# A change to a kernel

A Trainium2 kernel in raw Bass. Each change is traced through the code before it is run; then its result is given, and at the end why.

## The inputs

From the reference program:

~~~python
D_MODEL = 1024
BATCH = 1
SEQ = 256
DEPTH = 1
DEC_BATCH = 8
DEC_SEQ = 8
PAST_LEN = 2048
PAGE_SIZE = 128
MIX_WIDTH = D_MODEL
POOL_WIDTH = MIX_WIDTH // 2
POOL_WINDOWS = (2, 4, 8, 16)
POOL_GROUPS = len(POOL_WINDOWS)
POOL_GROUP_DIM = POOL_WIDTH // POOL_GROUPS
POOL_MAX = max(POOL_WINDOWS)
DN_WIDTH = MIX_WIDTH - POOL_WIDTH
DN_HEAD_DIM = 128
DN_HEADS = DN_WIDTH // DN_HEAD_DIM
CONV_W = 4
DN_CHUNK = 64
IN_WIDTH = POOL_WIDTH + 4 * DN_WIDTH + 2 * DN_HEADS
N_EXPERTS = 32
TOP_K = 4
D_FF = D_MODEL
SWIGLU_LIMIT = 7.0
SWIGLU_ALPHA = 1.702
MOE_BLOCK = 128
PLE_DIM = 256
NORM_EPS = 1e-6
kernel_name = "hybrid_pool_gdn_moe_ple_step"
~~~

The reference program's inputs, by name, type and shape:

~~~text
x_prompt: float32 [1, 256, 1024]
x_sample: float32 [8, 8, 1024]
state_pool: float32 [1, 8, 15, 512]
state_conv: float32 [1, 8, 3, 1536]
state_ssm: float32 [1, 8, 4, 128, 128]
p_prompt: float32 [1, 1, 256, 256]
p_sample: float32 [1, 8, 8, 256]
ln_mix: float32 [1, 1024]
w_in: float32 [1, 1024, 2568]
pool_w: float32 [1, 4, 128, 128]
pool_scale: float32 [1, 512]
conv_w: float32 [1, 4, 1536]
a_log: float32 [1, 4]
dt_bias: float32 [1, 4]
dn_norm: float32 [1, 128]
w_out: float32 [1, 1024, 1024]
ln_moe: float32 [1, 1024]
router_w: float32 [1, 1024, 32]
router_b: float32 [1, 32]
w_gate: float32 [1, 32, 1024, 1024]
b_gate: float32 [1, 32, 1024]
w_up: float32 [1, 32, 1024, 1024]
b_up: float32 [1, 32, 1024]
w_down: float32 [1, 32, 1024, 1024]
b_down: float32 [1, 32, 1024]
ln_ple: float32 [1, 1024]
w_ple_gate: float32 [1, 1024, 1024]
w_ple: float32 [1, 256, 1024]
final_norm: float32 [1024]
~~~

## The kernel

This version passes the check below. Parts that the changes do not touch are left out, as marked.

~~~python
from contextlib import ExitStack
import concourse.bass as bass
from concourse import mybir
F32 = mybir.dt.float32
I32 = mybir.dt.int32
BF16 = mybir.dt.bfloat16
ALU = mybir.AluOpType
ACT = mybir.ActivationFunctionType
AX_X = mybir.AxisListType.X
P = 128
D_MODEL = 1024
KT = D_MODEL // P
SEQ = 256
DB, DS = 8, 8
NSAMP = DB * DS
T = SEQ + NSAMP
TILES = [(0, P), (P, P), (SEQ, NSAMP)]
NT = len(TILES)
POOL_W = 512
WINDOWS = (2, 4, 8, 16)
PG = len(WINDOWS)
PH = max(WINDOWS) - 1
HEADS = 4
CONV = 4
CH = CONV - 1
QKV_T = 3 * HEADS
IN_W = POOL_W + 4 * HEADS * P + 2 * HEADS
NB_IN = 5
E = 32
TOPK = 4
FF = 1024
LIMIT = 7.0
ALPHA = 1.702
PLE = 256
EPS = 1e-6
CAP = 64
PAIRS = E // 2
TURNS = PAIRS // 2
MID = TURNS // 2
EPAD = E + 2
RING = 8
SLOT = 4096
CPM = 4
RPP = 4
CPP = 3 * CPM
NCH = PAIRS * CPP
TURN = 2 * CPP
UEW = (PH + SEQ) + DB * (PH + DS)
QEW = (CH + SEQ) + DB * (CH + DS)
LEVELS = 7
OV_MAX = (T * TOPK - 1) // CAP
WIDE = 96
OV_CHUNKS = 6
OV_USES = 10
ROOT_D = D_MODEL ** -0.5
IN_ORDER = [2, 1, 3, 0, 4]
VU = [12, 13, 14, 15, 0, 1, 2, 3]
NORMED = [4, 5, 6, 7, 0, 1, 2, 3]
ORDER = [0, 2, 1]
def chain(eng, own):
    counts = {}
    def step(ins, s=None, value=None):
        s = own if s is None else s
        counts[s.name] = counts.get(s.name, 0) + 1
        ins.then_inc(s, 1)
        eng.wait_ge(s, counts[s.name] if value is None else value)
    return step
def trunk_kernel(nc, d, o):
    with ExitStack() as ctx:
        def sb(name, shape, dt=F32):
            return ctx.enter_context(nc.sbuf_tensor(name, shape, dt))
        def sem(name):
            return ctx.enter_context(nc.semaphore(name))
        ring = sb("ring", [P, RING, SLOT])
        X = sb("x_resid", [P, NT * D_MODEL])
        H = sb("h_region", [P, QKV_T * T])
        HT = sb("ht_region", [P, KT * T])
        Q = sb("q_region", [P, QKV_T * QEW])
        U = sb("u_region", [P, PG * UEW])
        Z = sb("z_region", [P, 2 * D_MODEL])
# ... lines 81 to 108 left out
        PS = ctx.enter_context(nc.psum_tensor("ps", [P, 8, 512], F32))
        x3 = X[:, :].rearrange("p (t d) -> p t d", t=NT)
        h3 = H[:, 0:NT * D_MODEL].rearrange("p (t d) -> p t d", t=NT)
# ... lines 112 to 118 left out
        VEC = {"ln_mix": 0, "ln_moe": 8, "ln_ple": 16, "pool_scale": 24, "dn_norm": 28, "conv_w": 29}
        def vec(name, i=0, n=1):
            return vecs[:, VEC[name] + i:VEC[name] + i + n]
        ln_moe_rows = vecs[:, 77:85]
        def sm(at, *shape):
            n = 1
            for s in shape:
                n *= s
            v = small[:, at:at + n]
            return v.rearrange("p (a b) -> p a b", a=shape[0]) if len(shape) == 2 else v
# ... lines 129 to 149 left out
        def prompt_cols(v, c, hist):
            return v[:, c, hist:hist + SEQ]
        def sample_cols(v, c, hist, lo=None, n=DS):
            lo = hist if lo is None else lo
            base = hist + SEQ
            return v[:, c, base:base + DB * (hist + DS)].rearrange("p (b w) -> p b w", b=DB)[:, :, lo:lo + n]
        def quads(region, n):
            return [region[0:n, i * HEADS * n:(i + 1) * HEADS * n].rearrange("p (h t) -> p h t", h=HEADS)
                    for i in range(6)]
# ... lines 159 to 175 left out
        xg = HT[:, 0:1024]
        xgT = HT[:, 1024:2048].rearrange("p (k s) -> p k s", k=KT)
        ind = HT[0:3 * E, 2048:2176].bitcast(BF16).rearrange("p (b s) -> p b s", b=2)
        gbuf, ubuf, sbuf_, hidf = (Q[:, i * 1024:(i + 1) * 1024] for i in range(4))
        hidT = hidf.rearrange("p (k s) -> p k s", k=KT)
        ybuf = U[:, 0:1024]
        Ssel = U[:, 1024:1408].rearrange("p (t s) -> p t s", t=NT)
# ... lines 183 to 188 left out
        def rt(i):
            return Q[:, T + i * 96:T + 96 + i * 96].rearrange("p (t e) -> p t e", t=NT)
# ... lines 191 to 243 left out
        filled = [sem(f"filled{b}") for b in range(8)]
        drained = [sem(f"drained{b}") for b in range(8)]
# ... lines 246 to 258 left out
        VM = {n: i + 1 for i, n in enumerate(
# ... lines 260 to 264 left out
        AM = {n: i + 1 for i, n in enumerate(
# ... lines 266 to 287 left out
        hid_act = sem("hid_act")
# ... lines 289 to 294 left out
        uses, fills = {}, [0] * 8
        def use(name, bank):
            uses[name] = (bank, fills[bank])
            fills[bank] += 1
        rr = [0]
        def nxt(name, banks=range(8)):
            banks = list(banks)
            use(name, banks[rr[0] % len(banks)])
            rr[0] += 1
# ... lines 304 to 333 left out
                nxt("R2q")
        for n in ["v0", "v2", "S1", "o0", "kS1", "o2", "qS1", "oT0", "op00", "v1", "op01", "oT2", "o1", "S2", "oT1",
                  "ns0a", "ns0b", "ns1a", "ns1b", "op20", "op21", "ns2a", "ns2b", "ns3a", "ns3b", "rT00", "rT01",
                  "op10", "rT2", "lg0", "op11", "rT10", "lg2", "rkA", "rT11", "lg1"]:
            nxt(n)
        for n, b in (("xta", 6), ("xtb", 7), ("rkB", 4), ("sgt", 5)):
            use(n, b)
        base = list(fills)
        for b in (6, 7):
            fills[b] += 13 * TURNS
        for t in range(NT):
            for hf in range(2):
                use(f"sc{t}{hf}", 6 + hf)
        use("pT0", 0), use("pT1", 1)
        for n in ([f"pp{t}{hf}" for t in range(NT) for hf in range(2)]
                  + [f"tT{t}{hf}" for t in range(NT) for hf in range(2)]
                  + [f"pg{t}{hf}" for t in range(NT) for hf in range(2)]):
            nxt(n)
        def bank(name):
            return PS[:, uses[name][0], :]
        def product_of(prefix, t, hf):
            n = TILES[t][1]
            p0 = hf * n if n < P else 0
            return bank(f"{prefix}{t}{hf}")[p0:p0 + n, :]
        def can_fill(eng, name):
            b, k = uses[name]
            if k:
                eng.wait_ge(drained[b], k)
        def is_filled(eng, name):
            b, k = uses[name]
            eng.wait_ge(filled[b], k + 1)
        def is_drained(eng, name):
            b, k = uses[name]
            eng.wait_ge(drained[b], k + 1)
        def fsem(name):
            return filled[uses[name][0]]
        def dsem(name):
            return drained[uses[name][0]]
        chunk_src = {"g": d["w_gate"][0], "u": d["w_up"][0], "d": d["w_down"][0]}
        def load_chunk(eng, c, pair_experts, s):
            cc = c % CPP
            r = cc % CPM // 2 * RPP * P
            w = chunk_src["gud"[cc // CPM]][bass.ds(pair_experts[cc % 2], 1)]
            eng.dma_start(slot(c), w[:, r:r + RPP * P, :].rearrange("a (p k) f -> p (a k) f", p=P)).then_inc(s, 16)
        def slot(c):
            return ring[:, c % RING, :].rearrange("p (k f) -> p k f", k=RPP)
        def ov_chunk(e, c):
            w = chunk_src["gud"[c // 2]][bass.ds(e, 1)]
            r = (c % 2) * 4 * P
            return w[:, r:r + 4 * P, :].rearrange("a (p k) f -> p (a k) f", p=P)
        block = ctx.enter_context(nc.Block())
        @block.sync
        def _(sp):
# ... lines 387 to 394 left out
            sp.dma_start(vrows[r:r + CONV * QKV_T, :],
                         d["conv_w"][0].rearrange("j (c p) -> (j c) p", p=P)).then_inc(vecs_in, 16)
            sp.dma_start(lnrows, d["ln_moe"][0].rearrange("(c w) -> c w", w=RPP * P)).then_inc(vecs_in, 16)
            sp.dma_start(st_conv, d["state_conv"][0].rearrange("b r c -> (b r) c")).then_inc(hist_in, 16)
            sp.dma_start(st_pool, d["state_pool"][0].rearrange("b r c -> (b r) c")).then_inc(hist_in, 16)
# ... lines 400 to 435 left out
            load_chunk(sp, 6, (0, 1), chunk_in[6])
            def experts_of(pair):
                return [sp.value_load(order[0:1, bass.ds(pair * 2 + a_, 1)], min_val=0, max_val=E - 1) for a_ in range(2)]
            def pair_loads(turn, half):
                es = experts_of(turn * 2 + half)
                for c in range(CPP):
                    cc = half * CPP + c
                    sp.wait_ge(chunk_used, turn * TURN + cc + 1 - RING)
                    load_chunk(sp, cc, es, chunk_in[cc])
            def turn_loads(lo, hi):
                with sp.Fori(lo, hi - 1) as i:
                    pair_loads(i, 1)
                    pair_loads(i + 1, 0)
                pair_loads(hi - 1, 1)
# ... lines 450 to 456 left out
            def overflow_block(j):
                e = sp.value_load(ov_e[0:1, bass.ds(j, 1)], min_val=0, max_val=E - 1)
                for c in range(OV_CHUNKS):
                    sp.wait_ge(chunk_used, MID * TURN - RING + c + 1)
                    sp.wait_ge(ov_used, j * OV_CHUNKS + c + 1)
                    sp.dma_start(ring[:, c, :].rearrange("p (k f) -> p k f", k=RPP), ov_chunk(e, c)
                                 ).then_inc(ovch_in[c], 16)
# ... lines 464 to 468 left out
            for c in range(RING):
                sp.wait_ge(chunk_used, MID * TURN - RING + c + 1)
                if c < OV_CHUNKS:
                    sp.wait_ge(ov_used, n_ov * OV_CHUNKS + (c + 1))
                    sp.nop().then_inc(slot_back, 1)
                load_chunk(sp, c, es, chunk_in[c])
            for c in range(RING, CPP):
                sp.wait_ge(chunk_used, MID * TURN + c + 1 - RING)
                load_chunk(sp, c, es, chunk_in[c])
            turn_loads(MID, TURNS)
# ... lines 479 to 486 left out
            for t, (t0, n) in enumerate(TILES):
                sp.wait_ge(v_mark, VM[f"yout{t}"])
                dst = o[0][0, t0:t0 + n] if t < 2 else o[1].rearrange("b s d -> (b s) d")
                sp.dma_start(dst, h3[0:n, t, :]).then_inc(out_done, 16)
            sp.wait_ge(out_done, 16 * NT)
            sp.wait_ge(pool_stored, 16)
# ... lines 493 to 575 left out
        def _(act):
            step = chain(act, a_step)
            a = nc.scalar
            def copy(out, in_, name):
                is_filled(act, name)
                step(a.activation(out, in_, ACT.Copy), dsem(name), uses[name][1] + 1)
# ... lines 582 to 604 left out
            def silu_conv(c):
                act.wait_ge(acc_ready, convord[c] + 1)
                step(a.activation(ct[:, c, :], ct[:, c, :], ACT.Silu), ct_ready)
            def square(i):
                if i >= 2:
                    is_filled(act, f"ss{i - 2}")
                step(a.activation(sqb[i % 2], ct[:, NORMED[i], :], ACT.Square,
                                  scale=float(P) ** 0.5 if NORMED[i] < 4 else 1.0), sq_ready)
            def norm_root(i):
                if i >= 3:
                    act.wait_ge(norm_ready, i - 2)
                is_filled(act, f"ss{i}")
                b = 1 if NORMED[i] < 4 else 0
                step(a.activation(rnb[i % 3], bank(f"ss{i}")[:, 0:T], ACT.Sqrt, bias=epsb[:, b:b + 1]),
                     dsem(f"ss{i}"), uses[f"ss{i}"][1] + 1)
            def evacuate(c):
                name = f"pr{c}"
                is_filled(act, name)
                src = bank(name)
                if c >= 16:
                    step(a.activation(zT[:, c - 16, :], src[:, 0:T], ACT.Silu), dsem(name), uses[name][1] + 1)
                    return
                v, cc, hist = (ue, c, PH) if c < 4 else (qe, c - 4, CH)
                step(a.activation(prompt_cols(v, cc, hist), src[:, 0:SEQ], ACT.Copy))
                step(a.activation(sample_cols(v, cc, hist), src[:, SEQ:T].rearrange("p (b s) -> p b s", b=DB),
                                  ACT.Copy), dsem(name), uses[name][1] + 1)
# ... lines 631 to 691 left out
            def output_root(t):
                m = tmp12[0:TILES[t][1], t, :]
                act.wait_ge(v_mark, VM[f"os{t}"])
                step(a.activation(m, m, ACT.Sqrt, scale=1.0 / P, bias=epsb[0:TILES[t][1], 0:1]), a_mark, AM[f"or{t}"])
# ... lines 696 to 704 left out
            def square_of(t, out, in_, acc, *name):
                n = TILES[t][1]
                step(a.activation(out, in_, ACT.Square, scale=ROOT_D, accum_out=acc[0:n]), *name)
            def scaled(t):
                n = TILES[t][1]
                act.wait_ge(v_mark, VM[f"r{t}"])
                step(a.activation(h3[0:n, t, :], x3[0:n, t, :], ACT.Copy, scale=rstd[0:n, t:t + 1]), a_mark, AM[f"h3{t}"])
            def exponent(t):
                n = TILES[t][1]
                act.wait_ge(v_mark, VM[f"m8{t}"])
                step(a.activation(exq[0:n, t, :], exq[0:n, t, :], ACT.Exp), a_mark, AM[f"exq{t}"])
# ... lines 716 to 725 left out
            act.wait_ge(v_mark, VM["x22"])
            square_of(2, h3[0:NSAMP, 2, :], x3[0:NSAMP, 2, :], ss[:, 2:3])
            step(a.activation(rstd[0:NSAMP, 2:3], ss[0:NSAMP, 2:3], ACT.Sqrt, bias=epsb[0:NSAMP, 0:1]), a_mark, AM["ss22"])
            copy(hT[:, :, SEQ:T], bank("rT2").rearrange("p (k t) -> p k t", k=KT), "rT2")
            scaled(2)
            act.wait_ge(v_mark, VM["x21a"])
            square_of(1, h3[:, 1, 0:512], x3[:, 1, 0:512], ss[:, 1:2], a_mark, AM["ss21a"])
            copy(hT[:, 0:4, P:SEQ], bank("rT10").rearrange("p (k t) -> p k t", k=4), "rT10")
            act.wait_ge(v_mark, VM["x21b"])
            square_of(1, h3[:, 1, 512:1024], x3[:, 1, 512:1024], ssb)
            act.wait_ge(v_mark, VM["sse"])
            step(a.activation(rstd[:, 1:2], ss[:, 1:2], ACT.Sqrt, bias=ssb), a_mark, AM["ss21b"])
# ... lines 738 to 740 left out
            exponent(1)
            copy(SgT[0][:, :, :], bank("sgt")[:, 0:384].rearrange("p (t s) -> p t s", t=NT), "sgt")
            def turns(lo, hi):
                with act.Fori(lo, hi) as i:
                    for half in range(2):
                        def lstep(ins, s, v):
                            ins.then_inc(s, 1)
                            act.wait_ge(s, v)
                        def aux(k, out, in_):
                            l = 13 * half + k
                            b, m = 6 + l % 2, l // 2
                            act.wait_ge(filled[b], base[b] + 1 + m + i * 13)
                            lstep(a.activation(out, in_, ACT.Copy), drained[b], base[b] + 1 + m + i * 13)
                        act.wait_ge(g_act, i * 2 + half + 2)
                        lstep(a.activation(sbuf_, gbuf, ACT.Sigmoid, scale=ALPHA), sig_act, i * 2 + half + 1)
                        aux(0, xg[:, 0:512], PS[:, 6 + (13 * half) % 2, :])
                        aux(1, xg[:, 512:1024], PS[:, 6 + (13 * half + 1) % 2, :])
                        aux(8, hidf[:, 0:512], PS[:, 6 + (13 * half + 8) % 2, :])
                        aux(9, hidf[:, 512:1024], PS[:, 6 + (13 * half + 9) % 2, :])
                        aux(10, SgT[1 - half][:, :, :],
                            PS[:, 6 + (13 * half + 10) % 2, 0:384].rearrange("p (t s) -> p t s", t=NT))
                        act.wait_ge(chunk_used, i * TURN + (half + 1) * CPP)
                        lstep(a.activation(ybuf, PS[:, 4:6, :].rearrange("p b f -> p (b f)"), ACT.Copy),
                              y_act, i * 2 + half + 2)
            turns(0, MID)
            act.wait_ge(v_mark, VM["table"])
            n_ov = act.value_load(ov_n[0:1, 0:1], min_val=0, max_val=OV_MAX)
            def overflow_block(j):
                def ovaux(k, out, in_, last=False):
                    b, m = k % 2, k // 2
                    act.wait_ge(ov_filled[b], 1 + m + j * OV_USES)
                    ins = a.activation(out, in_, ACT.Copy)
                    ins.then_inc(ov_drained[b], 1)
                    if not last:
                        act.wait_ge(ov_drained[b], 2 + m + j * OV_USES)
                ovaux(0, xg[:, 0:512], PS[:, 6, :])
                ovaux(1, xg[:, 512:1024], PS[:, 7, :])
                act.wait_ge(ovg_act, j + 1)
                a.activation(sbuf_, gbuf, ACT.Sigmoid, scale=ALPHA).then_inc(ovs_act, 1)
                ovaux(4, hidf[:, 0:512], PS[:, 6, :])
                ovaux(5, hidf[:, 512:1024], PS[:, 7, :])
                ovaux(6, SgT[0][:, 0:2, :], PS[:, 6, 0:256].rearrange("p (t s) -> p t s", t=2))
                ovaux(7, SgT[0][:, 2, :], PS[:, 7, 0:128])
                act.wait_ge(ov_used, j * OV_CHUNKS + 2 * OV_CHUNKS)
                a.activation(gbuf, PS[:, 4:6, :].rearrange("p b f -> p (b f)"), ACT.Copy).then_inc(ovy_act, 1)
                ovaux(8, xg[:, 0:512], PS[:, 6, :])
                ovaux(9, xg[:, 512:1024], PS[:, 7, :])
# ... lines 788 to 815 left out
        def _(pe):
            mm = nc.tensor.matmul
            seen = [0] * 8
            def fill(name):
                b, k = uses[name]
                assert k == seen[b], (name, k, seen[b])
                seen[b] += 1
                can_fill(pe, name)
                return PS[:, b, :]
            def tr(out, in_):
                n = in_.shape[0]
                return nc.tensor.transpose(out, in_, ident[0:n, 0:n])
# ... lines 828 to 843 left out
            def transposes(prefix, ready=None, order=range(NT)):
                for t in order:
                    t0, n = TILES[t]
                    if ready:
                        pe.wait_ge(v_mark, VM[f"{ready}{t}"])
                    for hf in range(2):
                        ps = fill(f"{prefix}{t}{hf}")
                        for k in range(4):
                            c0 = (hf * 4 + k) * P
                            last = tr(ps[:, k * n:(k + 1) * n], h3[0:n, t, c0:c0 + P])
                        last.then_inc(fsem(f"{prefix}{t}{hf}"), 1)
# ... lines 855 to 930 left out
            def per_head(name, n, m, lhs, rhs):
                ps = fill(name)
                for h in range(HEADS):
                    last = mm(ps[0:n, h * m:(h + 1) * m], lhs(h), rhs(h), start=True, stop=True)
                last.then_inc(fsem(name), 1)
# ... lines 936 to 986 left out
            def turn_outputs(t):
                t0, n = TILES[t]
                pe.wait_ge(v_mark, VM[f"rs{t}"])
                ps = fill(f"oT{t}")
                for h in range(HEADS):
                    last = tr(ps[:, h * n:(h + 1) * n], oN[t][0:n, h, :])
                last.then_inc(fsem(f"oT{t}"), 1)
            def state_update(h):
                pe.wait_ge(vmasked, h + 1)
                for q in range(2):
                    nm = f"ns{h}{'ab'[q]}"
                    rows = slice(q * NSAMP // 2, (q + 1) * NSAMP // 2)
                    mm(fill(nm), kN[rows, 2, h, :], vmb[rows, h % 2].rearrange("p b d -> p (b d)"), start=True, stop=True
                       ).then_inc(fsem(nm), 1)
# ... lines 1001 to 1018 left out
            def projection_part(t, hf, ks, ps):
                t0, n = TILES[t]
                for k in ks:
                    last = mm(ps, hT[:, k, t0:t0 + n], wo[:, k, hf * 512:(hf + 1) * 512],
                              start=(k == 0), stop=(k == KT - 1))
                if KT - 1 in ks:
                    last.then_inc(fsem(f"op{t}{hf}"), 1)
            def turn_raw(name, t, ks):
                t0, n = TILES[t]
                ps = fill(name)
                for i, k in enumerate(ks):
                    last = tr(ps[:, i * n:(i + 1) * n], x3[0:n, t, k * P:(k + 1) * P])
                last.then_inc(fsem(name), 1)
            def logits(t):
                t0, n = TILES[t]
                ps = fill(f"lg{t}")
                for k in range(KT):
                    last = mm(ps[0:n, 0:E], hT[:, k, t0:t0 + n], wrout[:, k, :], start=(k == 0), stop=(k == KT - 1))
                last.then_inc(fsem(f"lg{t}"), 1)
# ... lines 1038 to 1097 left out
            turn_raw("rT11", 1, range(4, 8))
            is_drained(pe, "rT10"), is_drained(pe, "rT11")
            logits(1)
            def gather(k0, fills):
                for hf in range(2):
                    ps, sm_ = fills(k0 + hf)
                    for t in range(NT):
                        last = mm(ps, Ssel[:, t, :], h3[:, t, hf * 512:(hf + 1) * 512], start=(t == 0), stop=(t == NT - 1))
                    last.then_inc(sm_, 1)
            def turn(k0, fills, src):
                for hf in range(2):
                    ps, sm_ = fills(k0 + hf)
                    for k in range(4):
                        c0 = hf * RPP * P
                        last = tr(ps[:, k * P:(k + 1) * P], src[:, c0 + k:c0 + RPP * P:RPP])
                    last.then_inc(sm_, 1)
            first_banks = [fill("xta"), fill("xtb")]
            pe.wait_ge(bias_ready, 16 * 12)
            for ps in first_banks:
                mm(ps, zerob[:, :], bias3[0:E, 0:512], start=True, stop=False, skip_group_check=True)
            def gather_turned(t):
                n = TILES[t][1]
                for hf in range(2):
                    c0 = hf * RPP * P
                    for k in range(4):
                        last = mm(first_banks[hf][:, k * P:(k + 1) * P], h3[0:n, t, c0 + k:c0 + RPP * P:RPP], Ssel[0:n, t, :],
                                  start=False, stop=(t == ORDER[-1]), skip_group_check=True)
                    if t == ORDER[-1]:
                        last.then_inc(fsem(("xta", "xtb")[hf]), 1)
# ... lines 1127 to 1131 left out
            for c0, last_one in ((0, strictb), (E, onesb)):
                mm(ps[:, c0:c0 + E], onesb[:, :], selb[:, 0, :], start=True, stop=False)
                mm(ps[:, c0:c0 + E], onesb[:, :], selb[:, 2, :], start=False, stop=False)
                last = mm(ps[:, c0:c0 + E], last_one[:, :], selb[:, 1, :], start=False, stop=True)
            last.then_inc(fsem("rkB"), 1)
            gather_turned(2)
# ... lines 1138 to 1146 left out
            for b in range(5):
                pe.wait_ge(drained[b], base[b])
            for s in (g_act, up_act, y_act):
                pe.nop().then_inc(s, 1)
            def turn_body(i, n_ov=None, last=False):
                if True:
                    for half in range(2):
                        pair = i * 2 + half
                        width = P // 4 if last and half else CAP
                        def aux(k):
                            l = 13 * half + k
                            b, m = 6 + l % 2, l // 2
                            pe.wait_ge(drained[b], base[b] + m + i * 13)
                            return PS[:, b, :], filled[b]
                        def product(c0, b0, lhs, bias):
                            for hf in range(2):
                                mm(PS[:, b0 + hf, :], ind[:, half, :],
                                   biases[bias][:, hf * 512:(hf + 1) * 512], start=True, stop=False, skip_group_check=True)
                            for c in range(c0, c0 + CPM, 2):
                                for a_ in range(2):
                                    pe.wait_ge(chunk_in[half * CPP + c + a_], i * 16 + 16)
                                w = [slot(half * CPP + c + a_) for a_ in range(2)]
                                for kk in range(RPP):
                                    k = (c - c0) // 2 * RPP + kk
                                    for hf in range(2):
                                        for s0_ in range(0, P, width):
                                            a_ = s0_ // (WIDE if width < CAP else CAP)
                                            ins = mm(PS[s0_:s0_ + width, b0 + hf, :], lhs[:, k, s0_:s0_ + width],
                                                     w[a_][:, kk, hf * 512:(hf + 1) * 512],
                                                     start=False, stop=(k == KT - 1),
                                                     skip_group_check=True,
                                                     **({"tile_position": (0, s0_)} if width < CAP else {}))
                                            if kk == RPP - 1 and hf == 1 and s0_ + width in (CAP if width == CAP else WIDE, P):
                                                ins.then_inc(chunk_used, 1)
                        pe.wait_ge(pair_sel, pair + 1)
                        pe.wait_ge(drained[6], base[6] + i * 13 + 7 * half)
                        pe.wait_ge(drained[7], base[7] + i * 13 + 6 * half)
                        if n_ov is not None and half == 0:
                            for s in ov_drained:
                                pe.wait_ge(s, n_ov * OV_USES + 1)
                        pe.wait_ge(g_act, pair + 1)
                        product(0, 0, xgT, 0)
                        pe.wait_ge(up_act, pair + 1)
                        product(CPM, 2, xgT, 1)
                        pe.wait_ge(pair_sel, pair + 2)
                        gather(0, aux)
                        pe.wait_ge(y_act, pair + 1)
                        pe.wait_ge(v_mark, VM["ybuf_zero"])
                        for t, (t0, n) in enumerate(TILES):
                            for hf in range(2):
                                ps, sm_ = aux(2 + 2 * t + hf)
                                mm(ps[0:n, :], SgT[1 - half][:, t, 0:n], ybuf[:, hf * 512:(hf + 1) * 512],
                                   start=True, stop=True).then_inc(sm_, 1)
                        pe.wait_ge(hid_act, pair + 1)
                        turn(8, aux, ubuf)
                        ps, sm_ = aux(10)
                        for t in range(NT):
                            ins = tr(ps[:, t * P:(t + 1) * P], Sgat[:, t, :])
                        ins.then_inc(sm_, 1)
                        turn(11, aux, xg)
                        product(2 * CPM, 4, hidT, 2)
            def turns(lo, hi, n_ov=None):
                with pe.Fori(lo, hi) as i:
                    turn_body(i, n_ov)
            def scatter(fillb, sg, y):
                for t, (t0, n) in enumerate(TILES):
                    for hf in range(2):
                        ps, sm_ = fillb(t, hf)
                        mm(ps[0:n, :], sg[:, t, 0:n], y[:, hf * 512:(hf + 1) * 512], start=True, stop=True
                           ).then_inc(sm_, 1)
            turns(0, MID)
            for b in (6, 7):
                pe.wait_ge(drained[b], base[b] + 13 * MID)
            pe.wait_ge(y_act, 2 * MID + 1)
            for s in ov_drained:
                pe.nop().then_inc(s, 1)
            pe.wait_ge(v_mark, VM["table"])
            n_ov = pe.value_load(ov_n[0:1, 0:1], min_val=0, max_val=OV_MAX)
            def overflow_block(j):
                def ovaux(k):
                    b, m = k % 2, k // 2
                    pe.wait_ge(ov_drained[b], m + 1 + j * OV_USES)
                    return PS[:, 6 + b, :], ov_filled[b]
                def ovproduct(c0, b0, lhs, bias):
                    for hf in range(2):
                        mm(PS[:, b0 + hf, :], ind[:, 0, :],
                           biases[bias][:, hf * 512:(hf + 1) * 512], start=True, stop=False)
                    for c in range(c0, c0 + 2):
                        pe.wait_ge(ovch_in[c], j * 16 + 16)
                        w = ring[:, c, :].rearrange("p (k f) -> p k f", k=4)
                        for kk in range(4):
                            k = (c - c0) * 4 + kk
                            for hf in range(2):
                                last = mm(PS[:, b0 + hf, :], lhs[:, k, :], w[:, kk, hf * 512:(hf + 1) * 512],
                                          start=False, stop=(k == KT - 1))
                        last.then_inc(ov_used, 1)
                def ovdrained(k):
                    pe.wait_ge(ov_drained[k % 2], k // 2 + 2 + j * OV_USES)
# ... lines 1245 to 1252 left out
                turn(4, ovaux, ubuf)
                def turn_gates(k0):
                    for k, ts in ((k0, (0, 1)), (k0 + 1, (2,))):
                        ps, sm_ = ovaux(k)
                        for q, t in enumerate(ts):
                            last = tr(ps[:, q * P:(q + 1) * P], Sgat[:, t, :])
                        last.then_inc(sm_, 1)
                turn_gates(6)
                ovdrained(4), ovdrained(5)
                ovproduct(4, 4, hidT, 2)
                pe.wait_ge(ov_next, j + 1)
                gather(8, ovaux)
                pe.wait_ge(ovy_act, j + 1)
                ovdrained(6), ovdrained(7)
                scatter(lambda t, hf: ovaux(10 + 2 * t + hf), SgT[0], gbuf)
                ovdrained(8), ovdrained(9)
                turn(16, ovaux, xg)
                turn_gates(18)
            with pe.If(n_ov > 0):
                with pe.Fori(0, OV_MAX) as j:
                    with pe.If(j < n_ov):
                        overflow_block(j)
            turns(MID, TURNS - 1, n_ov)
            turn_body(TURNS - 1, last=True)
            for b in (6, 7):
                seen[b] += 13 * TURNS
            pe.wait_ge(tail_in, 16 * 4)
            for k in range(2):
                ps = fill(f"pT{k}")
                for t, (t0, n) in enumerate(TILES):
                    last = tr(ps[:, t0:t0 + n], pin[0:n, t, k * P:(k + 1) * P])
                last.then_inc(fsem(f"pT{k}"), 1)
            pe.wait_ge(y_act, PAIRS + 1)
            scatter(lambda t, hf: (fill(f"sc{t}{hf}"), fsem(f"sc{t}{hf}")), SgT[1], ybuf)
            is_drained(pe, "pT0"), is_drained(pe, "pT1")
            for t, (t0, n) in enumerate(TILES):
                for hf in range(2):
# ... lines 1290 to 1293 left out
                    last.then_inc(fsem(f"pp{t}{hf}"), 1)
            transposes("tT", "h3")
            pe.wait_ge(wpg_in, 16)
            for t, (t0, n) in enumerate(TILES):
# ... lines 1298 to 1300 left out
        def _(dve):
# ... lines 1302 to 1304 left out
            def mark(ins, name):
                marked[0] += 1
                assert VM[name] == marked[0], (name, VM[name], marked[0])
                ins.then_inc(v_mark, 1)
                dve.wait_ge(v_mark, marked[0])
            def drain(ins, name):
                step(ins, dsem(name), uses[name][1] + 1)
            def over(ap, h, m):
                n = ap.shape[0]
                return ap.unsqueeze(2).broadcast_to([n, h, m])
            def heads(ap, m):
                n = ap.shape[0]
                return ap.unsqueeze(1).broadcast_to([n, HEADS, m])
# ... lines 1318 to 1322 left out
            def evac_hT(prefix, ln, order=range(NT)):
                for t in order:
                    t0, n = TILES[t]
                    for hf in range(2):
                        name = f"{prefix}{t}{hf}"
                        is_filled(dve, name)
                        w = vec(ln, hf * 4, 4).unsqueeze(2).broadcast_to([P, 4, n])
                        drain(v.tensor_tensor(hT[:, hf * 4:hf * 4 + 4, t0:t0 + n],
                                              bank(name)[:, 0:4 * n].rearrange("p (k t) -> p k t", k=4), w,
                                              ALU.mult), name)
# ... lines 1333 to 1349 left out
            def conv(c):
                is_drained(dve, f"pr{c + 4}")
                is_drained(dve, "sc")
                dve.wait_ge(ext_zero, PG + QKV_T)
                for out, col in ((ct[:, c, 0:SEQ], lambda j: qe[:, c, j:j + SEQ]),
                                 (ct[:, c, SEQ:T].rearrange("p (b s) -> p b s", b=DB),
                                  lambda j: sample_cols(qe, c, CH, j))):
                    step(v.tensor_scalar(out, col(0), vec("conv_w", c), None, ALU.mult))
                    for j in range(1, CONV):
                        ins = v.scalar_tensor_tensor(out=out, in0=col(j), scalar=vec("conv_w", j * QKV_T + c),
                                                     in1=out, op0=ALU.mult, op1=ALU.add)
                        step(ins, acc_ready if j == CONV - 1 and len(out.shape) == 3 else None)
# ... lines 1362 to 1406 left out
            def ps4(name, n, m):
                return bank(name)[0:n, 0:HEADS * m].rearrange("p (h t) -> p h t", h=HEADS)
            for t, (t0, n) in enumerate(TILES):
                D = scratch[t][0]
# ... lines 1411 to 1456 left out
            def new_value(t, name):
                n = TILES[t][1]
                is_filled(dve, name)
                drain(v.tensor_tensor(vN[0:n, t], ps4(name, n, P), over(beta[0:n, t, :], HEADS, P), ALU.mult), name)
            def output_norm(t):
                n = TILES[t][1]
                m = tmp12[0:n, t, :]
                dve.wait_ge(a_mark, AM[f"sq{t}"])
                mark(v.tensor_reduce(m, sqo[t], AX_X, ALU.add), f"os{t}")
                dve.wait_ge(a_mark, AM[f"or{t}"])
                step(v.reciprocal(m, m))
                is_drained(dve, f"o{t}")
                mark(v.tensor_tensor(oN[t][0:n], oN[t][0:n], over(m, HEADS, P), ALU.mult), f"rs{t}")
            def output_turned(t):
                t0, n = TILES[t]
                is_filled(dve, f"oT{t}")
                is_drained(dve, "pr19")
                drain(v.scalar_tensor_tensor(out=hT[:, 4:8, t0:t0 + n], in0=ps4(f"oT{t}", P, n),
                                             scalar=vec("dn_norm"), in1=zT[:, :, t0:t0 + n],
                                             op0=ALU.mult, op1=ALU.mult), f"oT{t}")
# ... lines 1477 to 1498 left out
            def add_half(t, hf):
                nm = f"op{t}{hf}"
                n = TILES[t][1]
                is_filled(dve, nm)
                xs = x3[0:n, t, hf * 512:(hf + 1) * 512]
                drain(v.tensor_tensor(xs, product_of("op", t, hf), xs, ALU.add), nm)
            def add_projection(t):
                dve.wait_ge(xagain_in[t], 16)
                for hf in range(2):
                    add_half(t, hf)
                mark(v.memset(small[:, 159:160], 0.0), f"x2{t}")
            def state_add(h):
                dve.wait_ge(s0_scaled, h + 1)
                for q in range(2):
                    nm = f"ns{h}{'ab'[q]}"
                    is_filled(dve, nm)
                    sv = s0[:, 4 * q:4 * q + 4, h, :]
                    drain(v.tensor_tensor(sv, sv, ps4(nm, P, P), ALU.add), nm)
            def second_rstd(t):
                n = TILES[t][1]
                dve.wait_ge(a_mark, AM[f"ss2{t}"])
                mark(v.reciprocal(rstd[0:n, t:t + 1], rstd[0:n, t:t + 1]), f"r{t}")
# ... lines 1521 to 1535 left out
            def ranks(t, ps):
                return v.scalar_tensor_tensor(out=rank[:, 0:E, t], in0=ps, scalar=1.0, in1=selb[:, t, :],
                                              op0=ALU.add, op1=ALU.mult)
            def match_first(t, e):
                return v.tensor_scalar(Ssel[:, t, e * CAP:(e + 1) * CAP], iotaf[:, 1:CAP + 1], rank[:, e, t:t + 1], None,
                                       ALU.is_equal)
# ... lines 1542 to 1580 left out
            def select(half, es, wide=CAP):
                cols = ((0, wide), (wide, P))
                def match(a_):
                    (c0, c1), e = cols[a_], es[a_]
                    io = iotaf[:, 1:c1 - c0 + 1].unsqueeze(1).broadcast_to([P, NT, c1 - c0])
                    rv = rank[:, bass.ds(e, 1), :].rearrange("p a t -> p (a t)").unsqueeze(2).broadcast_to([P, NT, c1 - c0])
                    return v.tensor_tensor(Ssel[:, :, c0:c1], io, rv, ALU.is_equal)
                def weigh(a_):
                    (c0, c1), e = cols[a_], es[a_]
                    ev = gate[:, bass.ds(e, 1), :].rearrange("p a t -> p (a t)").unsqueeze(2).broadcast_to([P, NT, c1 - c0])
                    return v.tensor_tensor(Sgat[:, :, c0:c1], Ssel[:, :, c0:c1], ev, ALU.mult)
                def mark_expert(a_):
                    (c0, c1), e = cols[a_], es[a_]
                    return v.tensor_copy(ind[:, half, c0:c1], ident3[:, bass.ds(e, 1)].broadcast_to([3 * E, c1 - c0]))
                return match, weigh, mark_expert
            def experts_of(pair):
                return [dve.value_load(order[0:1, bass.ds(pair * 2 + a_, 1)], min_val=0, max_val=E) for a_ in range(2)]
            def scaled_turn(name, k0):
                w = ln_moe_rows[:, k0:k0 + 4].unsqueeze(2).broadcast_to([P, 4, P])
                return (xgT[:, k0:k0 + 4, :], name.rearrange("p (k s) -> p k s", k=4), w, ALU.mult)
# ... lines 1601 to 1654 left out
            def turn_body(i, last=False):
                if True:
                    VPP = 7
                    for half in range(2):
                        pair = i * 2 + half
                        cnt_ = [0]
                        def lstep(ins):
                            cnt_[0] += 1
                            k = half * VPP + cnt_[0]
                            ins.then_inc(v_loop, 1)
                            dve.wait_ge(v_loop, i * (2 * VPP) + k)
                        def lmark(ins, s, value):
                            ins.then_inc(s, 1)
                            dve.wait_ge(s, value)
                        def aux(k, op, *args):
                            l = 13 * half + k
                            b, m = 6 + l % 2, l // 2
                            dve.wait_ge(filled[b], base[b] + 1 + m + i * 13)
                            lmark(op(*args), drained[b], base[b] + 1 + m + i * 13)
                        def auxbank(k):
                            return PS[:, 6 + (13 * half + k) % 2, :]
                        v.memset(small[:, 154:155], 0.0).then_inc(v_loop, 1)
                        cnt_[0] += 1
                        match, weigh, mark_expert = select(1 - half, experts_of(pair + 1),
                                                           WIDE if last and half == 0 else CAP)
                        lstep(match(0)), lstep(match(1)), lstep(weigh(0)), lstep(weigh(1))
                        dve.wait_ge(chunk_used, i * TURN + half * CPP + CPM)
                        lmark(v.tensor_scalar(gbuf, PS[:, 0:2, :].rearrange("p b f -> p (b f)"), LIMIT, None, ALU.min),
                              g_act, pair + 2)
                        lstep(mark_expert(0))
                        lmark(mark_expert(1), pair_sel, pair + 2)
                        dve.wait_ge(chunk_used, i * TURN + half * CPP + 2 * CPM)
                        lmark(v.tensor_scalar(ubuf, PS[:, 2:4, :].rearrange("p b f -> p (b f)"), LIMIT, -LIMIT,
                                              ALU.min, ALU.max), up_act, pair + 2)
                        lstep(v.scalar_tensor_tensor(out=ubuf, in0=ubuf, scalar=1.0, in1=gbuf, op0=ALU.add, op1=ALU.mult))
                        dve.wait_ge(sig_act, pair + 1)
                        lmark(v.tensor_tensor(ubuf, ubuf, sbuf_, ALU.mult), hid_act, pair + 1)
                        for t, (t0, n) in enumerate(TILES):
                            for hf in range(2):
                                k = 2 + 2 * t + hf
                                xs = x3[0:n, t, hf * 512:(hf + 1) * 512]
                                aux(k, v.tensor_tensor, xs, auxbank(k)[0:n, :], xs, ALU.add)
                        aux(11, v.tensor_tensor, *scaled_turn(auxbank(11), 0))
                        aux(12, v.tensor_tensor, *scaled_turn(auxbank(12), 4))
                        assert cnt_[0] == VPP
            def turns(lo, hi):
                with dve.Fori(lo, hi) as i:
                    turn_body(i)
            turns(0, MID)
            n_ov = dve.value_load(ov_n[0:1, 0:1], min_val=0, max_val=OV_MAX)
            def overflow_block(j):
                e = dve.value_load(ov_e[0:1, bass.ds(j, 1)], min_val=0, max_val=E - 1)
                oc = [0]
                def ostep(ins):
                    oc[0] += 1
                    ins.then_inc(v_ov, 1)
                    dve.wait_ge(v_ov, j * 11 + oc[0])
                def omark(ins, s):
                    ins.then_inc(s, 1)
                    dve.wait_ge(s, j + 1)
                def ovaux(k, op, *args):
                    b, m = k % 2, k // 2
                    dve.wait_ge(ov_filled[b], 1 + m + j * OV_USES)
                    op(*args).then_inc(ov_drained[b], 1)
                    dve.wait_ge(ov_drained[b], 2 + m + j * OV_USES)
                rel = small[:, 156:159]
# ... lines 1721 to 1787 left out
_INS = ['x_prompt', 'x_sample', 'state_pool', 'state_conv', 'state_ssm', 'p_prompt', 'p_sample', 'ln_mix', 'w_in',
        'pool_w', 'pool_scale', 'conv_w', 'a_log', 'dt_bias', 'dn_norm', 'w_out', 'ln_moe', 'router_w', 'router_b',
        'w_gate', 'b_gate', 'w_up', 'b_up', 'w_down', 'b_down', 'ln_ple', 'w_ple_gate', 'w_ple', 'final_norm']
_OUTS = [(1, SEQ, D_MODEL), (DB, DS, D_MODEL), (1, 1, PH, POOL_W), (1, 1, CH, QKV_T * P), (1, 1, HEADS, P, P),
         (1, DB, PH, POOL_W), (1, DB, CH, QKV_T * P), (1, DB, HEADS, P, P)]
def kernel(**inputs):
# ... lines 1794 to 1799 left out
    for name in _INS:
        a = _np.ascontiguousarray(inputs[name])
        arrays[f"in_{name}"] = a
        d[name] = nc.dram_tensor(f"in_{name}", a.shape, _mybir.dt.from_np(a.dtype), kind="ExternalInput").ap()
    o = [nc.dram_tensor(f"out_{i}", shape, _mybir.dt.float32, kind="ExternalOutput").ap()
# ... lines 1805 to 1809 left out
~~~

## The check

Each version is built for the chip and then run in the instruction-level simulator with its race detector on. The run must end, and the outputs must be finite and agree with the reference within bounds. A version can fail by a data race, a semaphore race, a deadlock, NaN or inf, wrong values, a read of memory that it has not written, or a refusal by the build. The simulator fills memory that was never written with NaN and refuses most reads of bytes that still belong to an earlier tile.

## Change 1, to the kernel above

~~~diff
--- before.py
+++ after.py
@@ -52,6 +52,7 @@
 WIDE = 96
 OV_CHUNKS = 6
 OV_USES = 10
+AUX = 11
 ROOT_D = D_MODEL ** -0.5
 IN_ORDER = [2, 1, 3, 0, 4]
 VU = [12, 13, 14, 15, 0, 1, 2, 3]
@@ -340,7 +341,7 @@
             use(n, b)
         base = list(fills)
         for b in (6, 7):
-            fills[b] += 13 * TURNS
+            fills[b] += AUX * TURNS
         for t in range(NT):
             for hf in range(2):
                 use(f"sc{t}{hf}", 6 + hf)
@@ -747,18 +748,16 @@
                             ins.then_inc(s, 1)
                             act.wait_ge(s, v)
                         def aux(k, out, in_):
-                            l = 13 * half + k
+                            l = AUX * half + k
                             b, m = 6 + l % 2, l // 2
-                            act.wait_ge(filled[b], base[b] + 1 + m + i * 13)
-                            lstep(a.activation(out, in_, ACT.Copy), drained[b], base[b] + 1 + m + i * 13)
+                            act.wait_ge(filled[b], base[b] + 1 + m + i * AUX)
+                            lstep(a.activation(out, in_, ACT.Copy), drained[b], base[b] + 1 + m + i * AUX)
                         act.wait_ge(g_act, i * 2 + half + 2)
                         lstep(a.activation(sbuf_, gbuf, ACT.Sigmoid, scale=ALPHA), sig_act, i * 2 + half + 1)
-                        aux(0, xg[:, 0:512], PS[:, 6 + (13 * half) % 2, :])
-                        aux(1, xg[:, 512:1024], PS[:, 6 + (13 * half + 1) % 2, :])
-                        aux(8, hidf[:, 0:512], PS[:, 6 + (13 * half + 8) % 2, :])
-                        aux(9, hidf[:, 512:1024], PS[:, 6 + (13 * half + 9) % 2, :])
+                        aux(8, hidf[:, 0:512], PS[:, 6 + (AUX * half + 8) % 2, :])
+                        aux(9, hidf[:, 512:1024], PS[:, 6 + (AUX * half + 9) % 2, :])
                         aux(10, SgT[1 - half][:, :, :],
-                            PS[:, 6 + (13 * half + 10) % 2, 0:384].rearrange("p (t s) -> p t s", t=NT))
+                            PS[:, 6 + (AUX * half + 10) % 2, 0:384].rearrange("p (t s) -> p t s", t=NT))
                         act.wait_ge(chunk_used, i * TURN + (half + 1) * CPP)
                         lstep(a.activation(ybuf, PS[:, 4:6, :].rearrange("p b f -> p (b f)"), ACT.Copy),
                               y_act, i * 2 + half + 2)
@@ -1104,6 +1103,15 @@
                     for t in range(NT):
                         last = mm(ps, Ssel[:, t, :], h3[:, t, hf * 512:(hf + 1) * 512], start=(t == 0), stop=(t == NT - 1))
                     last.then_inc(sm_, 1)
+            def gather_rows_turned(k0, fills):
+                for hf in range(2):
+                    ps, sm_ = fills(k0 + hf)
+                    c0 = hf * RPP * P
+                    for k in range(4):
+                        for t in range(NT):
+                            last = mm(ps[:, k * P:(k + 1) * P], h3[:, t, c0 + k:c0 + RPP * P:RPP], Ssel[:, t, :],
+                                      start=(t == 0), stop=(t == NT - 1))
+                    last.then_inc(sm_, 1)
             def turn(k0, fills, src):
                 for hf in range(2):
                     ps, sm_ = fills(k0 + hf)
@@ -1154,9 +1162,9 @@
                         pair = i * 2 + half
                         width = P // 4 if last and half else CAP
                         def aux(k):
-                            l = 13 * half + k
+                            l = AUX * half + k
                             b, m = 6 + l % 2, l // 2
-                            pe.wait_ge(drained[b], base[b] + m + i * 13)
+                            pe.wait_ge(drained[b], base[b] + m + i * AUX)
                             return PS[:, b, :], filled[b]
                         def product(c0, b0, lhs, bias):
                             for hf in range(2):
@@ -1179,8 +1187,8 @@
                                             if kk == RPP - 1 and hf == 1 and s0_ + width in (CAP if width == CAP else WIDE, P):
                                                 ins.then_inc(chunk_used, 1)
                         pe.wait_ge(pair_sel, pair + 1)
-                        pe.wait_ge(drained[6], base[6] + i * 13 + 7 * half)
-                        pe.wait_ge(drained[7], base[7] + i * 13 + 6 * half)
+                        pe.wait_ge(drained[6], base[6] + i * AUX + 6 * half)
+                        pe.wait_ge(drained[7], base[7] + i * AUX + 5 * half)
                         if n_ov is not None and half == 0:
                             for s in ov_drained:
                                 pe.wait_ge(s, n_ov * OV_USES + 1)
@@ -1189,7 +1197,7 @@
                         pe.wait_ge(up_act, pair + 1)
                         product(CPM, 2, xgT, 1)
                         pe.wait_ge(pair_sel, pair + 2)
-                        gather(0, aux)
+                        gather_rows_turned(0, aux)
                         pe.wait_ge(y_act, pair + 1)
                         pe.wait_ge(v_mark, VM["ybuf_zero"])
                         for t, (t0, n) in enumerate(TILES):
@@ -1203,7 +1211,6 @@
                         for t in range(NT):
                             ins = tr(ps[:, t * P:(t + 1) * P], Sgat[:, t, :])
                         ins.then_inc(sm_, 1)
-                        turn(11, aux, xg)
                         product(2 * CPM, 4, hidT, 2)
             def turns(lo, hi, n_ov=None):
                 with pe.Fori(lo, hi) as i:
@@ -1216,7 +1223,7 @@
                            ).then_inc(sm_, 1)
             turns(0, MID)
             for b in (6, 7):
-                pe.wait_ge(drained[b], base[b] + 13 * MID)
+                pe.wait_ge(drained[b], base[b] + AUX * MID)
             pe.wait_ge(y_act, 2 * MID + 1)
             for s in ov_drained:
                 pe.nop().then_inc(s, 1)
@@ -1275,7 +1282,7 @@
             turns(MID, TURNS - 1, n_ov)
             turn_body(TURNS - 1, last=True)
             for b in (6, 7):
-                seen[b] += 13 * TURNS
+                seen[b] += AUX * TURNS
             pe.wait_ge(tail_in, 16 * 4)
             for k in range(2):
                 ps = fill(f"pT{k}")
@@ -1667,12 +1674,12 @@
                             ins.then_inc(s, 1)
                             dve.wait_ge(s, value)
                         def aux(k, op, *args):
-                            l = 13 * half + k
+                            l = AUX * half + k
                             b, m = 6 + l % 2, l // 2
-                            dve.wait_ge(filled[b], base[b] + 1 + m + i * 13)
-                            lmark(op(*args), drained[b], base[b] + 1 + m + i * 13)
+                            dve.wait_ge(filled[b], base[b] + 1 + m + i * AUX)
+                            lmark(op(*args), drained[b], base[b] + 1 + m + i * AUX)
                         def auxbank(k):
-                            return PS[:, 6 + (13 * half + k) % 2, :]
+                            return PS[:, 6 + (AUX * half + k) % 2, :]
                         v.memset(small[:, 154:155], 0.0).then_inc(v_loop, 1)
                         cnt_[0] += 1
                         match, weigh, mark_expert = select(1 - half, experts_of(pair + 1),
@@ -1689,13 +1696,15 @@
                         lstep(v.scalar_tensor_tensor(out=ubuf, in0=ubuf, scalar=1.0, in1=gbuf, op0=ALU.add, op1=ALU.mult))
                         dve.wait_ge(sig_act, pair + 1)
                         lmark(v.tensor_tensor(ubuf, ubuf, sbuf_, ALU.mult), hid_act, pair + 1)
+                        aux(0, v.tensor_tensor, *scaled_turn(auxbank(0), 0))
+                        aux(1, v.tensor_tensor, *scaled_turn(auxbank(1), 4))
                         for t, (t0, n) in enumerate(TILES):
                             for hf in range(2):
                                 k = 2 + 2 * t + hf
                                 xs = x3[0:n, t, hf * 512:(hf + 1) * 512]
                                 aux(k, v.tensor_tensor, xs, auxbank(k)[0:n, :], xs, ALU.add)
-                        aux(11, v.tensor_tensor, *scaled_turn(auxbank(11), 0))
-                        aux(12, v.tensor_tensor, *scaled_turn(auxbank(12), 4))
+                        b, m = 6 + (AUX * half + 10) % 2, (AUX * half + 10) // 2
+                        dve.wait_ge(filled[b], base[b] + 1 + m + i * AUX)
                         assert cnt_[0] == VPP
             def turns(lo, hi):
                 with dve.Fori(lo, hi) as i:
~~~

### Trace

1. Hunks in diff order.
   - `AUX = 11` is added.
   - `fills[b] += AUX * TURNS` changes the host's count for banks 6 and 7 past the turns.
   - ACT `aux` uses 11 in place of 13; its k = 0 and 1 copies into `xg` go.
   - `gather_rows_turned` is new: stationary is strided `h3`, moving is `Ssel`, output is 128-column blocks of an aux bank.
   - PE `aux` uses 11; the `drained[6]`/`drained[7]` waits become `6 * half` and `5 * half`.
   - The PE calls the new gather, and `turn(11, aux, xg)` goes. `AUX * MID` and `seen[b] += AUX * TURNS` follow.
   - DVE `aux` and `auxbank` use 11; uses 0 and 1 now write `xgT`; 11 and 12 go; a bare `filled` wait for k = 10 is added.

2. Bank counts. Half 0 has l = 0..10: bank 6 takes 0,2,4,6,8,10 (six), bank 7 takes five. Half 1 has l = 11..21: bank 6 takes 12,14,16,18,20 (five), bank 7 takes 11,13,15,17,19,21 (six). Each bank gets 11 per turn, matching `i * AUX`. Before half 1, `6 * half` and `5 * half` match six and five. For l = 11, m = 5 on bank 7, so the PE waits for five earlier drains; for l = 12, m = 6 on bank 6. Turn 4 starts at base+44 on both, equal to the wait `base[b] + AUX * MID`. Turn 7 ends at base+88 = `AUX * TURNS` with TURNS = 8. The first `sc00` fill therefore has the right k, and the assert in `fill` holds.

3. Are all indices consumed exactly once? The PE fills 0,1 (gather), 2..7 (scatter), 8,9 (`turn(8, aux, ubuf)`), 10. The DVE drains 0..7, ACT drains 8,9,10. That is eleven fills and eleven drains, in index order on each engine.

4. Value of the new gather. The old path was xg[s, d] = sum over tokens of Ssel[tok, s]·h3[tok, d], then a transpose of columns `c0 + k : c0 + 512 : 4`. The new matmul is lhsT.T @ rhs with lhsT = h3[:, t, c0+k::4] (128 columns) and rhs = Ssel[:, t, :], giving out[p, s] = sum h3[tok, c0+4p+k]·Ssel[tok, s]. This equals the old transposed block k, hf. `scaled_turn(auxbank(0), 0)` writes `xgT` k 0..3 and `scaled_turn(auxbank(1), 4)` k 4..7, as 11 and 12 did.

5. Do the repeated `start=True` matmuls in one bank spoil earlier blocks? The Trainium skill's PSUM page says the start flag clears bits over the bank, not data. Block k runs t = 0,1,2 and stops before block k+1 starts; no partial sum is open when the bits are cleared. Blocks cover columns 0-127 up to 384-511, all 512 columns, so nothing unwritten is read. Widths are 128 fp32 columns per matmul, inside one bank; operands are SBUF.

6. Tile 2 has only 64 tokens, while h3[:, 2, :] spans 128 partitions. Is there NaN in rows 64..127? The old `gather` contracted over exactly the same h3 and Ssel bytes, all 128 rows, at this point in each half, so any NaN there would already have reached a sum. The new reads touch the same bytes, after the same `pair_sel` wait, so they demand no new initialised bytes.

7. `xgT` WAR and RAW. It is now overwritten in mid-half. Its last reader for this pair is `product(CPM, 2, xgT, 1)`. The DVE waits `chunk_used` at `2 * CPM` and then `filled` for k = 0, which the PE raises after that product; matmuls complete in program order by the TensorE page. Down product reads `hidT`, in Q, not `xgT`. The next reader is the next half's gate product, behind the drained waits of step 2, which include both `xgT` drains. Both directions are ordered.

8. Deadlock by the move of drains 0 and 1 to the DVE? First half: PE gate needs `g_act` >= 1 (nop), up needs `up_act` >= 1, gather needs `pair_sel` >= pair+2. The DVE raises `pair_sel` after only the gate product. PE gather fills l = 0 and 1; use 2 waits for the drain of 0. The DVE reaches that drain after `up_act`, `sig_act` and `hid_act`; `sig_act` comes from ACT, which waits only `g_act`. The DVE then drains 0..7, the PE needs `hid_act` (already raised) for 8 and 9, ACT drains 8,9,10, the DVE's last wait needs the fill of 10. That fill waits for the drain of 8 by ACT. No edge points back. The same chain serves turn 4 and the last half of turn 7, where the down product ends the chain.

9. Removed waits of DVE k = 11 and 12. They ordered the DVE behind the PE's read of `Sgat`. The next half begins with `match` on Ssel and `weigh` on Sgat. Ssel's last read is the gather, behind `filled` for k = 1. Sgat's last read is the three transposes of k = 10, incrementing after t = 2; the added line waits base+1+5 in half 0 on bank 6, and for l = 21 (m = 10) base+11+11i on bank 7. That is the exact fill. Both WARs close.

10. `ind`: half h writes `ind[:, 1-h]`, last read at the start of the previous half's down product. `dve.wait_ge(chunk_used, ... + CPM)` for the current gate stands before `mark_expert` and follows that product on the PE. The overflow block's slot 0 was last read in half 0's down product, earlier than half 1's k = 10 fill. Closed.

11. The old DVE waits also implied that ACT had drained 8..10. Does the DVE now overtake ACT? Before its next `chunk_used` wait it writes `small`, Ssel and Sgat; ACT reads PSUM, gbuf and writes sbuf_, hidf, SgT, ybuf. gbuf is rewritten after `sig_act` was waited. No shared bytes lose order.

12. ACT's lost waits: sbuf_ is rewritten after `g_act` pair+2, raised after the DVE's product with sbuf_. hidf waits `filled` for 8, past the previous down product. SgT waits `filled` for 10, past the scatter; its next PE read follows the drained waits (l = 10 is bank 6's sixth, l = 21 bank 7's eleventh). ybuf waits `chunk_used`.

13. Semaphore races: `filled` is raised only by the PE. `drained[b]` is raised by two engines, but each fill waits for the earlier drain, and each drainer waits for its fill. Handover 6 (DVE) to 8 (ACT) runs through the PE. The handover from the last ACT drain to the next half's DVE drain 0 or 1 runs through the PE's fill too.

14. `xg` in overflow. ACT writes it at `ovaux(0, ...)` and 1 before its own use, and again at 8 and 9 before `turn(16, ovaux, xg)`. No printed read relies on a turn's `xg`. `overflow_block` is partly left out; its counts use OV_USES, untouched. VPP: memset, two matches, two weighs, `mark_expert(0)` and the fused multiply give 7, so the assert holds.

15. No fault was found. The riskiest access is the next half's `weigh` into Sgat against the PE transposes of k = 10, closed by `dve.wait_ge(filled[b], base[b] + 1 + m + i * AUX)`. Residual risk lies in left-out lines that could hold an old count. The forecast is a pass.

Verdict before the run: it passes the check (chance of passing: 90 in 100).

### Result

The version failed with a data race.

~~~text
RaceCondition: Single-core race (core 0)
READ(q_region) without proper synchronization with prior op WRITE(q_region) which is Activation instruction #189, but this READ is only synchronized with Activation instructions through #188.
Prior Instruction I-1529 : ACT Activation wait:S[filled7]>=R[Activation_tmp_1523] out=[dt.float32@q_region_set+3584:[[4164, 128], [1, 512]]] in=[dt.float32@ps_set+3584:[[4096, 128], [1, 512]], 0, 1, 0] func=ActivationFunctionType.Copy  update:S[drained7]++1
Current Instruction I-2995 :  PE Matmult wait:S[chunk_in11]>=R[PE_tmp_2828] out=[dt.float32@ps_set+2048:[[4096, 64], [1, 512]]] in=[dt.float32@ring_set+8192:[[32768, 128], [1, 512]], dt.float32@q_region_set+3584:[[4164, 128], [1, 64]]] start_tensor_calc=False stop_tensor_calc=False tile_size=(128, 64) tile_position=(0, 0) 
~~~

## Trying a fix

The message pairs Activation #189, which writes `q_region` at 3584 and raises `drained7`, with a PE matmul reading there under `chunk_in11`. 3584 is 3 * 1024 + 512, the second half of `hidf`: use 9 of half 0 (l = 9, bank 7) against the down product at k = 4..7. The PE is synchronized only through #188, the copy of use 8, because the fill of use 10 waits for bank 6. In the old order `turn(11, aux, xg)` filled l = 11 on bank 7 and so waited for the drain of 9; the change removed that call. Half 1 has the same gap: l = 20, bank 6, while use 10 is l = 21 on bank 7. The repair must make the PE wait for drain 9 in either half, directly before the down product.

~~~diff
--- before.py
+++ after.py
@@ -1212,4 +1212,6 @@
                             ins = tr(ps[:, t * P:(t + 1) * P], Sgat[:, t, :])
                         ins.then_inc(sm_, 1)
+                        l = AUX * half + 9
+                        pe.wait_ge(drained[6 + l % 2], base[6 + l % 2] + 1 + l // 2 + i * AUX)
                         product(2 * CPM, 4, hidT, 2)
             def turns(lo, hi, n_ov=None):
~~~

The wait asks for base+5+11i on bank 7 in half 0 and base+11+11i on bank 6 in half 1, exactly the drain of use 9. Use 8 is already covered by the fill of use 10. ACT reaches drain 9 without needing the down product, so no cycle arises. Later increments of the waited semaphore follow later PE fills. The remaining risk is another ordering that the removed uses gave to left-out lines. Chance of passing: 90 in 100.

The patched version passed the check.

The run confirms that the added wait removes the reported race and that no further fault shows in the check; the patched version was not run on a chip. It cures the fault. It gives up the overlap of ACT's use 9 copy with the down product's bias matmuls and k = 0..3. "directly before the down product" is stricter than needed: before the k = 4 matmuls would do.

## Why change 1 failed

The deciding rule is in the Trainium skill's architecture page: the engines run in parallel and only semaphores order them. Before the change, the second half of `hidT` was protected by a wait meant for something else: the bank-reuse wait in the first fill of `turn(11, aux, xg)`, which stood ahead of the down product. On a chip the PE could multiply stale `hidT`.

The trace in hindsight. Step 12 fell short. For `hidf` it checked only the overwrite ("hidf waits `filled` for 8, past the previous down product") and never asked what makes the PE wait for ACT's write before reading `hidT`. Step 7 even named the read, "Down product reads `hidT`, in Q", and passed on.

Step 9 listed the waits lost with uses 11 and 12 on the DVE. The PE waits inside the deleted `turn(11, aux, xg)` were never listed, although each `aux(k)` call carries `pe.wait_ge(drained[b], base[b] + m + i * AUX)`. Step 3 counted fills and drains correctly, but a balanced count shows nothing about who waits for the last drains.

Before the run, one question would have shown it: which PE wait ahead of the product asks for a fifth drain on `drained[7]` in half 0? None does; the patched version adds it. Step 15 therefore forecast a pass wrongly and ranked the wrong access as riskiest. The counts in steps 2 and 9 hold.

To carry over. When a change removes an instruction together with its waits, list every earlier write that those waits covered and check that another wait still stands before the next reader of those bytes. For a PE fill removed from a rotation of PSUM banks, this means recomputing which earlier drains the remaining fills wait for, per bank and per half, and finding the drains whose SBUF output is now read without a wait.
